# A change to a kernel

A Trainium2 kernel in Tile. Each change is traced through the code before it is run; then its result is given, and at the end why.

## The inputs

From the reference program:

~~~python
D_MODEL = 1024
BATCH = 1
SEQ = 2048
DEPTH = 1
CTX_LEN = 256
GRID_W = 64
RET_HEADS = 4
RET_DK = 128
RET_DV = 128
RET_CHUNK = 128
RET_W = RET_HEADS * RET_DV
RET_SCALE = RET_DK ** -0.5
ATT_HEADS = 8
ATT_KV_HEADS = 2
ATT_GROUP = ATT_HEADS // ATT_KV_HEADS
ATT_HD = 64
ATT_W = ATT_HEADS * ATT_HD
ATT_SCALE = ATT_HD ** -0.5
Q_BLOCK = 128
MIX_W = RET_W + ATT_W
D_FF = 4 * D_MODEL
ROPE_BASE = 10000.0
EPS = 1e-6
RQ_OFF = 0
RK_OFF = RQ_OFF + RET_HEADS * RET_DK
RV_OFF = RK_OFF + RET_HEADS * RET_DK
RG_OFF = RV_OFF + RET_W
AQ_OFF = RG_OFF + RET_W
AK_OFF = AQ_OFF + ATT_W
AV_OFF = AK_OFF + ATT_KV_HEADS * ATT_HD
D_IN = AV_OFF + ATT_KV_HEADS * ATT_HD
SPLIT_IDX = [RK_OFF, RV_OFF, RG_OFF, AQ_OFF, AK_OFF, AV_OFF]
kernel_name = "hybrid_retention_gqa_dit_layer"
_drawn_inputs = setup_inputs
def setup_inputs(seed: int = 0) -> dict:
    key = jax.random.key(seed)
    ks = jax.random.split(key, 17)
    f32 = jnp.float32
    nrm = lambda k, shape, s: jax.random.normal(k, shape, f32) * s
    base_rate = -(5.0 + jnp.arange(RET_HEADS, dtype=f32)) * np.float32(np.log(2.0))
    return {
        "x": nrm(ks[0], (BATCH, SEQ, D_MODEL), 1.0),
        "c": nrm(ks[1], (BATCH, D_MODEL), 1.0),
        "ctx": nrm(ks[2], (BATCH, CTX_LEN, D_MODEL), 1.0),
        "c_ctx": nrm(ks[3], (D_MODEL,), 1.0),
        "w_mod": nrm(ks[4], (DEPTH, D_MODEL, 6 * D_MODEL), 0.01),
        "b_mod": nrm(ks[5], (DEPTH, 6 * D_MODEL), 0.02),
        "norm1_g": 1.0 + nrm(ks[6], (DEPTH, D_MODEL), 0.02),
        "norm2_g": 1.0 + nrm(ks[7], (DEPTH, D_MODEL), 0.02),
        "w_in": nrm(ks[8], (DEPTH, D_MODEL, D_IN), D_MODEL ** -0.5),
        "w_out": nrm(ks[9], (DEPTH, MIX_W, D_MODEL), MIX_W ** -0.5),
        "ret_log_rate": base_rate[None, None, :] + nrm(ks[10], (DEPTH, 2, RET_HEADS), 0.05),
        "ret_gn_g": 1.0 + nrm(ks[11], (DEPTH, RET_W), 0.02),
        "q_norm_g": 1.0 + nrm(ks[12], (DEPTH, ATT_HD), 0.02),
        "k_norm_g": 1.0 + nrm(ks[13], (DEPTH, ATT_HD), 0.02),
        "w_ff1": nrm(ks[14], (DEPTH, D_MODEL, D_FF), D_MODEL ** -0.5),
        "w_ff2": nrm(ks[15], (DEPTH, D_FF, D_MODEL), D_FF ** -0.5),
        "final_norm_g": 1.0 + nrm(ks[16], (D_MODEL,), 0.02),
    }
def setup_inputs(seed=0):
    import zlib
    import numpy as np
    out = dict(_drawn_inputs(seed))
    spreads = {}
    factors = {'ctx': 4.538,
     'c_ctx': 7.475,
     'norm1_g': 8.0,
     'norm2_g': 8.0,
     'ret_gn_g': 8.0,
     'q_norm_g': 8.0,
     'k_norm_g': 8.0,
     'final_norm_g': 2.86}
    for name, (base, spread) in spreads.items():
        noise = np.random.default_rng([zlib.crc32(name.encode()), seed]).standard_normal(out[name].shape)
        drawn = base * np.exp(spread * noise) if base else spread * noise
        out[name] = jnp.asarray(drawn.astype(out[name].dtype))
    for name, factor in factors.items():
        out[name] = (out[name] * factor).astype(out[name].dtype)
    return out
~~~

## The kernel

This version passes the check below. Parts that the changes do not touch are left out, as marked.

~~~python
import math
from contextlib import ExitStack
import numpy as np
import concourse.bass as bass
import concourse.tile as tile
from concourse import mybir
from concourse._compat import with_exitstack
from concourse.masks import make_identity
F32 = mybir.dt.float32
F32R = mybir.dt.float32r
F16 = mybir.dt.float16
BF16 = mybir.dt.bfloat16
# ... lines 13 to 15 left out
AX = mybir.AxisListType
PSUM = bass.MemoryType.PSUM
DRAM = bass.MemoryType.DRAM
P = 128
D = 1024
KT = D // P
SEQ = 2048
CTX = 256
NT = SEQ // P
# ... lines 25 to 28 left out
HD = 64
DFF = 4096
EPS = 1e-6
# ... lines 32 to 36 left out
C_RQ, C_RK, C_RV, C_RG, C_AQ, C_AKV = 0, 512, 1024, 1536, 2048, 2560
# ... lines 38 to 42 left out
def layer_kernel(ctx: ExitStack, tc: tile.TileContext, a: dict, out: bass.AP):
    nc = tc.nc
    mm = nc.tensor.matmul
    const = ctx.enter_context(tc.tile_pool(name="const", bufs=1, reuse_waits="tile"))
# ... lines 47 to 49 left out
    def split(hi, lo, src, eng=None):
        nc.scalar.activation(hi, src, AF.Copy)
        (eng or nc.vector).tensor_tensor(lo, src, f32(hi), op=ALU.subtract)
    def split16(hi, lo, src, eng=None):
        nc.scalar.activation(hi, src, AF.Copy)
        (eng or nc.vector).tensor_tensor(lo, src, hi, op=ALU.subtract)
    half = const.tile([P, 8], F32, name="half")
    nc.gpsimd.memset(half, -0.5)
    def rsqrt(pool, src, n, scale, tag):
        v, y = (pool.tile([P, 8], F32, name=f"r{x}_{tag}", tag=f"r{x}")[:, :n] for x in "vy")
        nc.gpsimd.tensor_scalar(v, src, scale, EPS, op0=ALU.mult, op1=ALU.add)
        nc.gpsimd.tensor_tensor(y, v, half[:, :n], op=ALU.pow)
        return y
    def scratch(name, n, shape, dtype=F32):
        return [dram.tile(shape, dtype, name=f"{name}{i}", tag=f"{name}{i}") for i in range(n)]
    rk_d = scratch("rk", NK, [P, 512])
    rv_d = scratch("rv", NK, [P, 512])
    rg_d = scratch("rg", NT, [P, 512])
    aq_d = scratch("aq", NT, [P, 2, 4, P], F16)
    qt_d = scratch("qt", NT, [P, 512])
    kt_d = scratch("kt", NT, [P, 512])
    av_d = dram.tile([P, 2, NK, HD], F32, name="av", tag="av")
    sf_d = scratch("sf", NT, [P, 512])
    vm_d = dram.tile([P], F32, name="vm", tag="vm")
    sm_d = dram.tile([P, 6], F32, name="smd", tag="smd")
# ... lines 75 to 81 stand in the diff
    s1 = const.tile([P, 2, KT], F32, name="s1")
    a2 = const.tile([P, KT], F32, name="a2")
    s2 = const.tile([P, KT], F32, name="s2")
# ... lines 85 to 91 stand in the diff
        nc.vector.tensor_scalar_max(x, x, 1e-15)
        nc.vector.tensor_single_scalar(x.bitcast(I32), x.bitcast(I32), 0x7F800000, op=ALU.bitwise_and)
    keep = ctx.enter_context(ExitStack())
    kp = keep.enter_context(tc.tile_pool(name="kp", bufs=1, reuse_waits="tile"))
    ks = kp.tile([P, 2, NK * P], F16, name="ks")
    wv = kp.tile([P, 2, NK, VW + 1], F16, name="wv")
# ... lines 98 to 101 left out
    class Group:
        def __init__(self, n, t, g):
            self.n, self.t, self.g = n, t, g
            self.p, self.hi, self.lo, self.s, self.m = {}, {}, {}, {}, {}
        def load(self, pool=None, tag="qr", bufs=4):
            self.qr = (pool or qp).tile([P, 2, 4, P], F16, name="qr", tag=tag, bufs=bufs)
# ... lines 108 to 124 left out
        def maximum(self, i):
            h, r = i // 9, i % 9
            m = self.m.pop(i)
            if r < 8:
                src, dst = m, self.nm[:, h, r // 4, r % 4 : r % 4 + 1]
            else:
                src, dst = m.rearrange("p (e k) -> p e k", e=2), self.nm[:, h, :, 4]
# ... lines 132 to 137 left out
        def turn(self):
# ... lines 139 to 143 left out
        def rows2(self):
            lo = self.qr[96:, 1]
# ... lines 146 to 156 left out
        def cast(self, j):
            hi = self.hi[j] = pp.tile([P, 2, 512], F16, name="phi", tag="phi")
            nc.scalar.activation(hi, self.p[j], AF.Copy)
        def low(self, j, i=None):
            if i in (None, 0):
                self.lo[j] = pp.tile([P, 2, 512], F16, name="plo", tag="plo")
            lo, p, hi = self.lo[j], self.p[j], self.hi[j]
# ... lines 164 to 167 left out
        def values(self, j):
# ... lines 169 to 172 left out
            hi, lo = self.hi.pop(j), self.lo.pop(j)
# ... lines 174 to 188 left out
        def combine(self, ats):
            if self.g == 0:
                ats[self.t] = room_tile("ma")
            at = ats[self.t][:, 4 * HD * self.g : 4 * HD * (self.g + 1)]
# ... lines 193 to 197 left out
    with ExitStack() as st:
        xp = st.enter_context(tc.tile_pool(name="xp", bufs=4, reuse_waits="tile"))
        tp = st.enter_context(tc.tile_pool(name="tp", bufs=2, reuse_waits="tile"))
        hp = st.enter_context(tc.tile_pool(name="hp", bufs=6, reuse_waits="tile"))
        wp = st.enter_context(tc.tile_pool(name="wp", bufs=6, reuse_waits="tile"))
        sg = st.enter_context(tc.tile_pool(name="sg", bufs=3, reuse_waits="tile"))
        op = st.enter_context(tc.tile_pool(name="op", bufs=2, reuse_waits="tile"))
        sm = st.enter_context(tc.tile_pool(name="sm", bufs=3, reuse_waits="tile"))
        one = st.enter_context(tc.tile_pool(name="one", bufs=1, reuse_waits="tile"))
        psM = st.enter_context(tc.tile_pool(name="psM", bufs=1, space=PSUM, reuse_waits="tile"))
        psT = st.enter_context(tc.tile_pool(name="psT", bufs=2, space=PSUM, reuse_waits="tile"))
        psO = st.enter_context(tc.tile_pool(name="psO", bufs=5, space=PSUM, reuse_waits="tile"))
# ... lines 210 to 226 left out
            def __init__(self, q, b):
                self.q, self.w = q, {}
                self.b = b[:, q % 2 * self.W : (q % 2 + 1) * self.W]
# ... lines 230 to 267 left out
            def add(i, k):
                w = x.pop((i, k))
                if k == 0:
                    x["acc"] = one.tile([P, 512], F32, name="macc", tag="mb")
                for r in range(2):
                    c, acc = cc[:, k + r, :1], x["acc"]
                    if k + r == 0:
                        nc.vector.tensor_scalar_mul(acc, w[:, r], c)
                    else:
                        nc.vector.scalar_tensor_tensor(acc, w[:, r], c, acc, op0=ALU.mult, op1=ALU.add)
                if (i, k) != (1, KT - 2):
                    load(*((i, k + 2) if k + 2 < KT else (1, 0)))
# ... lines 280 to 282 left out
                    x["ps"] = psM.tile([P, 512], F32, name="mps", tag="mps")
# ... lines 284 to 314 left out
            ss = sm.tile([P, k], F32, name="ss", tag=f"ss{k}", bufs=2)
# ... lines 316 to 319 left out
                junk = tp.tile([P, D], BF16, name="junk", tag="junk", bufs=1)
# ... lines 321 to 356 left out
            hi = wp.tile([P, 2, 512], F32R, name="whi", tag="whi")
            lo = wp.tile([P, 2, 512], F32R, name="wlo", tag="wlo")
# ... lines 359 to 362 left out
        g2 = one.tile([P, 2, 2, HD], F32, name="g2")
# ... lines 364 to 380 left out
            t1 = op.tile([P, 512], F32, name="t1", tag="t1")
            t2 = op.tile([P, 512], F32, name="t2", tag="t2")
# ... lines 383 to 409 left out
        later = []
        def post(col, kind, i, ps):
# ... lines 412 to 419 left out
                y = op.tile([P, 512], F32, name="ys", tag="ys")
# ... lines 421 to 446 left out
                y = op.tile([P, 512], F32, name="ys", tag="ys")
# ... lines 448 to 457 left out
                y = op.tile([P, 512], F32, name="ys", tag="ys")
# ... lines 459 to 472 left out
            else:
# ... lines 474 to 489 left out
                def turn(kn=kn):
# ... lines 491 to 495 left out
        def value_parts():
# ... lines 497 to 513 left out
            def scale():
# ... lines 515 to 539 left out
        def ff_scales():
            x = {}
            def spread():
                w = xp.tile([P, D], F32, name="fs", tag="x", bufs=6)
# ... lines 544 to 558 left out
            def scales():
                b = x["b"] = sm.tile([P, 16], F32, name="fsb", tag="fsb", bufs=1)
                nc.vector.tensor_reduce(
                    b[:, 10:16], x["m"].rearrange("p (q a) -> p a q", a=6), axis=AX.X, op=ALU.max
                )
                nc.vector.tensor_copy(b[:, :4], b[:, 10:14])
                w1, w2, ma, ms, h, c = (b[:, i : i + 1] for i in range(6))
                nc.vector.scalar_tensor_tensor(h, ma, 32.0, ms, op0=ALU.mult, op1=ALU.add)
                nc.vector.tensor_scalar_mul(h, h, 1.001)
                nc.vector.tensor_tensor(c, ma, ms, op=ALU.add)
                nc.vector.scalar_tensor_tensor(c, w1, 1025.0, c, op0=ALU.mult, op1=ALU.mult)
                for v in (w1, w2, h, c):
                    binade(v)
                nc.vector.reciprocal(b[:, 6:7], h)
                nc.vector.tensor_scalar_mul(b[:, 6:7], b[:, 6:7], 4096.0)
                for v in (a2, s2):
                    nc.vector.tensor_scalar_mul(v, v, b[:, 6:7])
                nc.vector.reciprocal(sc1, w1)
                nc.vector.tensor_scalar_mul(sc1, sc1, 4096.0)
                nc.vector.reciprocal(b[:, 7:8], c)
# ... lines 579 to 593 stand in the diff
                nc.vector.tensor_reduce(m, g, axis=AX.X, op=ALU.max, apply_absolute_value=True)
                for v in (w, y, m):
                    binade(v)
                nc.vector.tensor_scalar_mul(y, y, 2.0**-10)
                nc.vector.tensor_tensor(gns[:, 0:1], y, y, op=ALU.mult)
# ... lines 599 to 602 left out
                nc.vector.reciprocal(t, sco)
                for i, v in enumerate((y, inv)):
                    h = xp.tile([P, D], F32, name="fh", tag="x", bufs=6)
                    nc.vector.tensor_scalar(h, g, t, v, op0=ALU.mult, op1=ALU.mult)
                    nc.sync.dma_start(g1_d[i].unsqueeze(0), h[:1])
            return [spread, scales, output_scales]
        def decay_tables():
            x = {}
            def load():
                x["rel"] = xp.tile([P, 4, P], F32, name="rel", tag="x", bufs=6)
                nc.sync.dma_start(x["rel"], a["rel"])
                w = x["w"] = xp.tile([P, D], F32, name="dw", tag="x", bufs=6)
                nc.sync.dma_start(w[:, :8], a["ret_log_rate"][0].rearrange("a b -> (a b)").partition_broadcast(P))
                nc.sync.dma_start(w[:, 8:10], a["pos"])
            def rates():
                w = x["w"]
                lr, u, w1, ln, z, zz, lg, big = (w[:, 8 * i : 8 * i + 8] for i in (0, 2, 3, 4, 5, 6, 7, 8))
# ... lines 620 to 648 left out
            def rest():
# ... lines 650 to 667 left out
        def products(ps, h, w, width, ks):
            hi, lo = h
            for k in ks:
                wh, wl = (x[:, k % 2, :width] for x in w[k // 2])
# ... lines 672 to 674 left out
        def start():
# ... lines 676 to 678 left out
            pairs = [load_x(G[i : i + 2]) for i in range(0, len(G), 2)]
            hs, w, begun, raw = new_h(G), [], {}, []
# ... lines 681 to 720 left out
        hs, w, begun = start()
# ... lines 722 to 779 left out
        for fn in later:
            fn()
    attn = ctx.enter_context(ExitStack())
    side = ctx.enter_context(ExitStack())
    def pool(stack, name, bufs=1, **kw):
        return stack.enter_context(tc.tile_pool(name=name, bufs=bufs, reuse_waits="tile", **kw))
# ... lines 786 to 791 left out
    sm = pool(side, "sm2", 3, side="right")
    xp = pool(side, "wx", 2, side="right")
    banks = ctx.enter_context(ExitStack())
# ... lines 795 to 810 left out
    def bank(i, shape=(P, 4, P)):
        return psX.tile(list(shape), F32, name=f"bank{i}", tag=f"bank{i}")
    events = {}
    def on(k, phase, fn, *args):
        events.setdefault((k, phase), []).append((fn, args))
    def run(k, phase):
        for fn, args in events.pop((k, phase), ()):
# ... lines 818 to 823 left out
        while what not in settled:
            link()
    def rsqrt_chain(src, n, scale, tag, chain=chain, eps=EPS):
        v, y = (sm.tile([P, n], F32, name=f"c{x}_{tag}", tag=f"c{x}_{tag}") for x in "vy")
        chain.append(lambda: nc.gpsimd.tensor_scalar(v, src, scale, eps, op0=ALU.mult, op1=ALU.add))
        chain.append(lambda: nc.gpsimd.tensor_tensor(y, v, half[:, :n], op=ALU.pow))
        return y
# ... lines 831 to 868 left out
    def room_tile(tag, dtype=F32, shape=(P, 512)):
        return rp.tile(list(shape), dtype, name=tag, tag=tag, bufs=BUFS.get(tag, 1))
# ... lines 871 to 911 left out
            nc.vector.tensor_tensor(new("at", c), x.pop(("ps", c)), dT, op=ALU.mult)
# ... lines 913 to 944 left out
            nc.gpsimd.tensor_tensor(o, o, x["gate", c], op=ALU.mult)
# ... lines 946 to 988 left out
    rest = []
    def rest_steps(n):
        for _ in range(min(n, len(rest))):
            fn, *args = rest.pop(0)
            fn(*args)
# ... lines 994 to 998 left out
        def fetch(k, n):
            w = xp.tile([P, 2, 512], F32, name="wos", tag="xr", bufs=3)
            src = a["w_out"][0, k * P : (k + 2) * P, n * 512 : (n + 1) * 512]
            nc.sync.dma_start(w, src.rearrange("(k p) n -> p k n", p=P))
            w_[k, n], w_[k + 1, n] = w[:, 0], w[:, 1]
        def gate(k, n):
            g = w_["g", k // 4][:, n * 512 : (n + 1) * 512]
            nc.gpsimd.tensor_tensor(w_[k, n], w_[k, n], g, op=ALU.mult)
        def part(k, n, i):
            c = slice(n * 512, (n + 1) * 512)
            if i == 0:
                nc.scalar.activation(wo[:, k, 0, c], w_[k, n], AF.Copy)
            else:
                nc.vector.tensor_tensor(wo[:, k, 1, c], w_[k, n], wo[:, k, 0, c], op=ALU.subtract)
# ... lines 1013 to 1023 left out
    def output_tile(t, k, last):
# ... lines 1025 to 1032 left out
                nc.tensor.transpose(y["ps"][:, q], src[:, q * P : (q + 1) * P], ident)
        def part(w, i):
            y[w, i] = room_tile(w + "hl"[i], F16, (P, 4, P))
            if i == 0:
                nc.scalar.activation(y[w, 0], y["ps"], AF.Copy)
            else:
                nc.vector.tensor_tensor(y[w, 1], y["ps"], y[w, 0], op=ALU.subtract)
        def product(n, k):
# ... lines 1041 to 1043 left out
            hi, lo = y[w, 0][:, k % 4], y[w, 1][:, k % 4]
            wh, wl = (wo[:, k, i, n * 512 : (n + 1) * 512] for i in range(2))
# ... lines 1046 to 1048 left out
        def add(n):
            c = slice(n * 512, (n + 1) * 512)
            xc = y["x"][:, c]
            nc.vector.scalar_tensor_tensor(xc, y["acc", n], sco, xc, op0=ALU.mult, op1=ALU.add)
        def square(n):
            if n == 0:
                y["ss"] = sm.tile([P, 2], F32, name="ss", tag="ss")
            c = slice(n * 512, (n + 1) * 512)
            junk = xp.tile([P, 512], F32, name="junk", tag="u")
            nc.scalar.activation(junk, y["x"][:, c], AF.Square, accum_out=y["ss"][:, n : n + 1])
        def store_x():
            nc.sync.dma_start(x1_d[t], y["x"])
        def root():
            ss = y["ss"]
# ... lines 1063 to 1071 left out
                nc.tensor.transpose(y["ps"][:, i], y["x"][:, (4 * q + i) * P : (4 * q + i + 1) * P], ident)
# ... lines 1073 to 1075 left out
            nc.vector.tensor_tensor(u, y["ps"], bc(a2[:, s].unsqueeze(2), [P, 4, P]), op=ALU.mult)
# ... lines 1077 to 1092 left out
        for j, at in enumerate(places):
# ... lines 1094 to 1096 left out
        made = k + places[15] + 1
# ... lines 1098 to 1100 left out
        on(made + 1, "late", root)
        on(made + 4, "late", norm)
        if last:
            for q in range(2):
                rest.extend([(f, q) for f in (transpose_x, modulate, shift_, store_h)])
            return made, made + 5
        for q in range(2):
            at = k + (31 if t == 1 else 27) + q
            on(at, "pe", transpose_x, q)
            on(at + 1, "early", modulate, q)
            on(at + 1, "late", shift_, q)
            on(at + 2, "dma", store_h, q)
        return made, at + 3
    halves = [list(range(NT - 1, NT // 2 - 1, -1)), list(range(NT // 2 - 1, -1, -1))]
    def h_pair(hf, j):
        x = {}
        def fetch(g):
            w = xp.tile([P, KT, P], F32, name="hb", tag="hb", bufs=2)
            nc.sync.dma_start(w, h2_d[halves[hf][j + 4 * g]])
            x[f"b1{g + 1}"], x[f"b2{g + 1}"] = w[:, :4], w[:, 4:]
        def add(to, p, q, at=None):
# ... lines 1122 to 1141 stand in the diff
    done = attention()
    retention(24)
    output_weights(44)
    for n, t in enumerate(range(NT - 1, -1, -1)):
        made_at, last = output_tile(t, R0 + 43 + RF * n, n == NT - 1)
        if t in halves[0][4:]:
# ... lines 1148 to 1342 stand in the diff
                run(k, phase)
# ... lines 1344 to 1437 stand in the diff
    def freqs(n):
        return (np.float32(10000.0) ** (-np.arange(n, dtype=f) / f(n))).astype(f)
    ang = (t[:, None] * freqs(64)).astype(f)
    c, s = np.cos(ang).astype(f), np.sin(ang).astype(f)
    ret = np.stack([np.concatenate([c, c], 1), np.concatenate([-s, s], 1)], 1)
    row = np.repeat(np.arange(SEQ // 64, dtype=f), 64)
    col = np.tile(np.arange(64, dtype=f), SEQ // 64)
# ... lines 1445 to 1482 left out
~~~

## The check

Each version is built for the chip and then run in the instruction-level simulator with its race detector on. The run must end, and the outputs must be finite and agree with the reference within bounds. A version can fail by a data race, a semaphore race, a deadlock, NaN or inf, wrong values, a read of memory that it has not written, or a refusal by the build. The simulator fills memory that was never written with NaN and refuses most reads of bytes that still belong to an earlier tile. Tile gives a tile its slot at its first write; tiles of one tag take their slots in the order in which the code first writes them, while other ready work may be reordered; a deadlock over slots is found when the kernel is built.

## Change 1, to the kernel above

~~~diff
--- before.py
+++ after.py
@@ -75,7 +75,9 @@
     g1_d = [dram.tile([D], F32, name=f"g1d{i}", tag=f"g1d{i}") for i in range(2)]
     h2_d = scratch("h2", NT, [P, KT, P])
     x1_d = scratch("x1", NT, [P, D])
-    hf_d = [scratch(f"hf{i}", 7, [P, 2, 4, 512], F16) for i in range(2)]
+    hf_d = scratch("hf", 7, [P, 2, 4, 512], F16)
+    u_d = [scratch(f"u{i}", 2, [4, P, 4, 4, P]) for i in range(4)]
+    wf_d = [scratch(f"wf{i}", 7, [P, 4, 2, 512], F16) for i in range(4)]
     gs_d = dram.tile([D], F32, name="gs", tag="gs")
     gate_d = [dram.tile([D], F32, name=f"gate{r}", tag=f"gate{r}") for r in range(2)]
     a1 = const.tile([P, 2, KT], F32, name="a1")
@@ -85,7 +87,7 @@
     wmx = const.tile([P, 88], F32, name="wmx")
     sc1 = const.tile([P, 1], F32, name="sc1")
     scu = const.tile([P, 1], F32, name="scu")
-    sc2 = const.tile([P, 1], F32, name="sc2")
+    scw = const.tile([P, 1], F32, name="scw")
     gns = const.tile([P, 2], F32, name="gns")
     sco = const.tile([P, 1], F32, name="sco")
     def binade(x):
@@ -579,15 +581,13 @@
                 nc.vector.tensor_scalar_mul(b[:, 7:8], b[:, 7:8], 64.0)
                 nc.vector.tensor_tensor(scu, h, w1, op=ALU.mult)
                 nc.vector.scalar_tensor_tensor(scu, scu, 2.0**-24, b[:, 7:8], op0=ALU.mult, op1=ALU.mult)
-                g, m = x["g", 1], b[:, 8:9]
-                nc.vector.tensor_reduce(m, g, axis=AX.X, op=ALU.max, apply_absolute_value=True)
-                binade(m)
-                nc.vector.scalar_tensor_tensor(w2, m, 2.0, w2, op0=ALU.mult, op1=ALU.mult)
-                nc.vector.reciprocal(m, w2)
-                nc.vector.tensor_scalar(g, g, m, 8192.0, op0=ALU.mult, op1=ALU.mult)
+                nc.vector.reciprocal(scw, w2)
+                nc.vector.tensor_scalar_mul(scw, scw, 4096.0)
+                g, t = x["g", 1], b[:, 8:9]
+                nc.vector.tensor_tensor(t, c, c, op=ALU.mult)
+                nc.vector.tensor_scalar_mul(t, t, 2.0**-24)
+                nc.vector.tensor_scalar(g, g, t, w2, op0=ALU.mult, op1=ALU.mult)
                 nc.sync.dma_start(gs_d.unsqueeze(0), g[:1])
-                nc.vector.tensor_tensor(sc2, c, c, op=ALU.mult)
-                nc.vector.scalar_tensor_tensor(sc2, sc2, 2.0**-25, w2, op0=ALU.mult, op1=ALU.mult)
             def output_scales():
                 b, g = x["b"], x["g", 0]
                 w, y, m, t = (b[:, i : i + 1] for i in (14, 15, 8, 9))
@@ -1122,20 +1122,24 @@
             x[to] = x[at] if at else xp.tile([P, 4, P], F32, name="hs", tag="hu", bufs=3)
             nc.gpsimd.tensor_tensor(x[to], x[p], x[q], op=ALU.subtract)
         def form(i, w):
+            if hf == 1:
+                f = hs[1, i][:, :, :, j * P : (j + 1) * P]
+                split16(f[:, 0], f[:, 1], x[w], nc.gpsimd if i % 2 else nc.vector)
+                return
             f = xp.tile([P, 2, 4, P], F16, name="hp", tag="hp", bufs=2)
             split16(f[:, 0], f[:, 1], x[w], nc.gpsimd)
             x["made"] = i, f
         def store():
             if "made" in x:
                 i, f = x.pop("made")
-                nc.sync.dma_start(hf_d[hf][i][:, :, :, j * P : (j + 1) * P], f)
+                nc.sync.dma_start(hf_d[i][:, :, :, j * P : (j + 1) * P], f)
         steps = [(fetch, 0), (fetch, 1), (add, "t1", "b12", "b11"), (form, 0, "b11"), (add, "t2", "b22", "t1")]
         steps += [(form, 5, "t1"), (add, "t3", "b22", "b12", "b12"), (form, 1, "t2"), (add, "t4", "b21", "t2", "t1")]
         steps += [(form, 3, "b21"), (form, 2, "t3"), (form, 6, "b22"), (form, 4, "t4")]
         def step(fn, *at):
             store()
             fn(*at)
-        return [lambda at=at: step(*at) for at in steps] + [store]
+        return [lambda at=at: step(*at) for at in steps] + [store] * (hf == 0)
     for i in range(3):
         on(18 + i, "begin", more_keys, 0, i)
         on(26 + 4 * i, "late", more_keys, 1, i)
@@ -1148,195 +1152,355 @@
             for i, step in enumerate(h_pair(0, 11 - t)):
                 on(last + (2 + i if i < 2 else 4 + 2 * i), "dma" if i < 2 else "late", step)
     FB = 256
-    NF = FB // P
     NB = DFF // FB
-    NM = NT // 2
-    ff = {}
+    AHEAD = 6
+    ITEMS = [(b, (0,)) for b in range(AHEAD)] + [(b, (0, 1)) for b in range(AHEAD, NB)]
+    ITEMS += [(b, (1,)) for b in range(AHEAD)]
+    PLACE = {b % NB: ((b - AHEAD) // 4, (b - AHEAD) % 4) for b in range(AHEAD, AHEAD + NB)}
+    ff = {"job": 0}
     early_ff = ctx.enter_context(ExitStack())
     late_ff = ctx.enter_context(ExitStack())
+    class Ring:
+        def __init__(self, *slots):
+            self.slots, self.n = [], 0
+            for slot in slots:
+                self.extend(*slot)
+        def extend(self, pool, tag, n):
+            self.slots += [(pool, tag, n)] * n
+            self.n = 0
+        def tile(self, shape, dtype, name):
+            pool, tag, n = self.slots[self.n % len(self.slots)]
+            self.n += 1
+            return pool.tile(list(shape), dtype, name=name, tag=tag, bufs=n)
+    hs = {}
     def open_early():
         attn.close()
         keep.close()
-        ff["h"] = pool(early_ff, "fh", 7)
-        ff["w1"] = pool(early_ff, "fw", 7)
-        ff["r"] = pool(early_ff, "fr")
-        ff["ps1"] = pool(early_ff, "fp1", 4, space=PSUM)
+        ff["h"] = [pool(early_ff, "fh0", 7)]
+        ff["w"] = Ring((pool(early_ff, "fw"), "w", 7))
+        ff["r"] = Ring((pool(early_ff, "fr"), "r", 6))
+        ff["ps"] = Ring((pool(early_ff, "fp1", space=PSUM), "p", 4))
     def open_late():
         room.close()
-        ff["w2"] = pool(late_ff, "fw2", 4, side="right")
-        ff["s"] = pool(late_ff, "fs", 4, side="right")
-        ff["up"] = pool(late_ff, "fq", 6, side="right")
-        ff["a"] = pool(late_ff, "fa", 8, side="right")
-        ff["x"] = pool(late_ff, "fx", 1, side="right")
+        ff["h"].append(pool(late_ff, "fh1", 7, side="right"))
+        ff["w"].extend(pool(late_ff, "fw2", side="right"), "w", 3)
+        ff["r"].extend(pool(late_ff, "fr2", side="right"), "r", 5)
+        ff["ps"].extend(pool(late_ff, "fp2", space=PSUM), "p", 2)
         ff["sm"] = pool(late_ff, "fsm", 2, side="right")
-        ff["ps2"] = [pool(late_ff, "fp2", 2, space=PSUM)]
         one = pool(late_ff, "f1", 1, side="right")
         ff["g2"] = one.tile([P, D], F32, name="g2b")
         nc.sync.dma_start(ff["g2"], gs_d.partition_broadcast(P))
         ff["fg"] = one.tile([P, D], F32, name="fgb")
         nc.sync.dma_start(ff["fg"], a["final_norm_g"].partition_broadcast(P))
-    raw1, w1, w2, hs = {}, {}, {}, {}
-    def fetch_w1(b):
-        f0 = b % NB * FB
+        for i in range(7):
+            hs[1, i] = ff["h"][1].tile([P, 2, 4, 512], F16, name="hf", tag="hf")
+    raw1, w1 = {}, {}
+    def fetch_w1(n):
+        if n >= len(ITEMS):
+            return
+        f0 = ITEMS[n][0] * FB
         for i in range(2):
             w = xp.tile([P, D], F32, name="w1r", tag="xr", bufs=3).rearrange("p (k n) -> p k n", k=4)
             src = a["w_ff1"][0, i * 512 : (i + 1) * 512, f0 : f0 + FB]
             nc.sync.dma_start(w, src.rearrange("(k p) n -> p k n", p=P))
             for j in range(2):
-                raw1[b, f"a{j + 1}{i + 1}"] = w[:, :, j * P : (j + 1) * P]
-    def sum_w1(b, to, x, y, op):
-        s = raw1[b, to] = xp.tile([P, 4, P], F32, name="w1s", tag="w1s", bufs=4)
-        nc.gpsimd.tensor_tensor(s, raw1[b, x], raw1[b, y], op=op)
+                raw1[n, f"a{j + 1}{i + 1}"] = w[:, :, j * P : (j + 1) * P]
+    def sum_w1(n, to, x, y, op):
+        if n < len(ITEMS):
+            s = raw1[n, to] = xp.tile([P, 4, P], F32, name="w1s", tag="w1s", bufs=4)
+            nc.gpsimd.tensor_tensor(s, raw1[n, x], raw1[n, y], op=op)
     SUMS1 = [("s1", "a21", "a22", ALU.add), ("s2", "s1", "a11", ALU.subtract)]
     SUMS1 += [("s3", "a11", "a21", ALU.subtract), ("s4", "a12", "s2", ALU.subtract)]
     FORMS1 = ["a11", "s2", "s3", "a12", "a22", "s1", "s4"]
-    def form_w1(b, i):
-        w = w1[b, i] = ff["w1"].tile([P, 2, 4, P], F16, name="w1f", tag="w1f")
-        src = raw1[b, FORMS1[i]]
-        nc.scalar.activation(w[:, 0], src, AF.Copy, scale=sc1)
-        nc.vector.scalar_tensor_tensor(w[:, 1], src, sc1, w[:, 0], op0=ALU.mult, op1=ALU.subtract)
-    queue2 = [(b, i, n) for b in range(2 * NB) for i in range(NF) for n in range(2)]
-    fetched, made = [], []
-    first2 = {}
-    def fetch_first():
-        for i in range(NF):
-            first2[i] = xp.tile([P, D], F32, name="w2r", tag="hb", bufs=2)
-            nc.sync.dma_start(first2[i], a["w_ff2"][0, i * P : (i + 1) * P, :])
-        for n in range(2):
-            first2["g", n] = xp.tile([P, 512], F32, name="g2h", tag="hu", bufs=3)
-            nc.sync.dma_start(first2["g", n], gs_d[n * 512 : (n + 1) * 512].partition_broadcast(P))
-    def gate_first(i, n):
-        w = first2[i][:, n * 512 : (n + 1) * 512]
-        nc.gpsimd.tensor_tensor(w, w, first2["g", n], op=ALU.mult)
-    def fetch_w2():
-        if len(fetched) < 2 * NF:
-            fetched.append(None)
-        elif len(fetched) < len(queue2):
-            b, i, n = queue2[len(fetched)]
-            f0 = b % NB * FB
-            w = ff["s"].tile([P, 512], F32, name="ws", tag="ws")
-            c = slice(n * 512, (n + 1) * 512)
-            nc.sync.dma_start(w, a["w_ff2"][0, f0 + i * P : f0 + (i + 1) * P, c])
-            fetched.append(w)
-    def make_w2(ahead=2):
-        if len(made) == len(queue2):
-            return
-        while len(fetched) < min(len(made) + 1 + ahead, len(queue2)):
-            fetch_w2()
-        b, i, n = queue2[len(made)]
-        c = slice(n * 512, (n + 1) * 512)
-        w = fetched[len(made)] if b else first2[i][:, c]
-        made.append(None)
-        if n == 0:
-            w2[b, i] = [ff["w2"].tile([P, D], F16, name=f"w2{x}", tag=f"w2{x}") for x in ("hi", "lo")]
-        hi, lo = w2[b, i]
-        if b:
-            nc.gpsimd.tensor_tensor(w, w, ff["g2"][:, c], op=ALU.mult)
-        split16(hi[:, c], lo[:, c], w)
-    def fetch_h(hf, i):
-        h = hs[i] = ff["h"].tile([P, 2, 4, 512], F16, name="hf", tag="hf")
-        nc.sync.dma_start(h, hf_d[hf][i])
-    us, pu = {}, {}
-    accs = []
-    def up_part(b, i, k):
+    def form_w1(n, i):
+        if n < len(ITEMS):
+            w = w1[n, i] = ff["w"].tile([P, 2, 4, P], F16, "w1f")
+            src = raw1.pop((n, FORMS1[i])) if i > 2 else raw1[n, FORMS1[i]]
+            nc.scalar.activation(w[:, 0], src, AF.Copy, scale=sc1)
+            nc.vector.scalar_tensor_tensor(w[:, 1], src, sc1, w[:, 0], op0=ALU.mult, op1=ALU.subtract)
+    def fetch_h(i):
+        h = hs[0, i] = ff["h"][0].tile([P, 2, 4, 512], F16, name="hf", tag="hf")
+        nc.sync.dma_start(h, hf_d[i])
+    pu = {}
+    stores = []
+    def up_part(n, i, hf, k):
         if k == 0:
-            pu[i] = ff["ps1"].tile([P, 512], F32, name="pu", tag="pu")
-        whi, wlo = (w1[b, i][:, x, k] for x in range(2))
-        hi, lo = (hs[i][:, x, k] for x in range(2))
-        mm(pu[i], whi, hi, start=k == 0, stop=False)
-        mm(pu[i], whi, lo, start=False, stop=False)
-        mm(pu[i], wlo, hi, start=False, stop=k == 3)
-    def new_r(name):
-        return ff["r"].tile([P, 512], F32, name=name, tag="v" if name == "v" else "r", bufs=1 if name == "v" else 5)
-    rs = {}
-    def relu(f, tg):
-        r = rs[f, tg]
-        nc.scalar.activation(r, r, AF.Relu, scale=scu)
-        nc.gpsimd.tensor_tensor(r, r, r, op=ALU.mult)
-    def up_split(f, tg):
-        us[f, tg] = [ff["up"].tile([P, 512], F16, name=f"u{x}", tag=f"u{x}") for x in ("hi", "lo")]
-        split16(*us[f, tg], rs.pop((f, tg)))
-    def up_out(i):
-        ps = pu.pop(i)
+            pu[hf, i] = ff["ps"].tile([P, 512], F32, "pu")
+        whi, wlo = (w1[n, i][:, x, k] for x in range(2))
+        hi, lo = (hs[hf, i][:, x, k] for x in range(2))
+        mm(pu[hf, i], whi, hi, start=k == 0, stop=False)
+        mm(pu[hf, i], whi, lo, start=False, stop=False)
+        mm(pu[hf, i], wlo, hi, start=False, stop=k == 3)
+    def up_out(n, i, hf):
+        ps = pu.pop((hf, i))
+        def new_r():
+            return ff["r"].tile([P, 512], F32, "r")
         def add(to, x):
             nc.vector.tensor_tensor(to, ps, x, op=ALU.add)
             return to
+        def done(r, f, tg):
+            nc.scalar.activation(r, r, AF.Relu, scale=scu)
+            nc.gpsimd.tensor_tensor(r, r, r, op=ALU.mult)
+            stores.append((ff["job"], ITEMS[n][0], hf, 2 * tg + f, r))
         if i == 0:
-            pu["v"] = new_r("v")
-            nc.scalar.activation(pu["v"], ps, AF.Copy)
+            pu[hf, "v"] = new_r()
+            nc.scalar.activation(pu[hf, "v"], ps, AF.Copy)
         elif i == 1:
-            pu["q"] = add(new_r("q"), pu["v"])
+            pu[hf, "q"] = add(new_r(), pu[hf, "v"])
         elif i == 2:
-            rs[1, 0] = add(new_r("w"), pu["q"])
+            pu[hf, "w"] = add(new_r(), pu[hf, "q"])
         elif i == 3:
-            rs[0, 0] = add(new_r("r"), pu["v"])
-            relu(0, 0)
+            done(add(new_r(), pu[hf, "v"]), 0, 0)
         elif i == 4:
-            pu["w"] = rs[1, 0]
-            rs[1, 0] = add(new_r("r"), pu["w"])
-            relu(1, 0)
+            done(add(new_r(), pu[hf, "w"]), 1, 0)
         elif i == 5:
-            rs[1, 1] = add(pu["w"], pu["w"])
-            relu(1, 1)
-            add(pu["q"], pu["q"])
+            done(add(pu[hf, "w"], pu[hf, "w"]), 1, 1)
+            add(pu[hf, "q"], pu[hf, "q"])
         elif i == 6:
-            rs[0, 1] = add(pu["q"], pu["q"])
-            relu(0, 1)
-    SPLIT_AFTER = {4: (0, 0), 5: (1, 0), 7: (1, 1), 10: (0, 1)}
-    FORMS_AT = [(0, 0), (1, 0), (3, 0), (5, 0)]
-    def down(b, m, n, acc):
-        c = slice(n * 512, (n + 1) * 512)
-        ps = ff["ps2"][(2 * m + n) // 2 % len(ff["ps2"])].tile([P, 512], F32, name="pd", tag="pd")
-        for f in range(NF):
-            uh, ul = (x[:, m % 4 * P : (m % 4 + 1) * P] for x in us[b, f, m // 4])
-            wh, wl = (x[:, c] for x in w2[b, f])
-            mm(ps, uh, wh, start=f == 0, stop=False)
-            mm(ps, uh, wl, start=False, stop=False)
-            mm(ps, ul, wh, start=False, stop=f == NF - 1)
-        nc.vector.scalar_tensor_tensor(acc[:, c], ps, sc2, acc[:, c], op0=ALU.mult, op1=ALU.add)
-    def load_acc(t):
-        acc = ff["a"].tile([P, D], F32, name="acc", tag="acc")
-        nc.sync.dma_start(acc, x1_d[t])
-        return acc
-    def square(acc, ss):
-        junk = ff["x"].tile([P, D], BF16, name="junk", tag="junk")
-        nc.scalar.activation(junk[:, : acc.shape[1]], acc, AF.Square, accum_out=ss)
-    def finish(t, acc, r, spread=False, c=slice(0, D)):
-        def whole():
-            nc.vector.scalar_tensor_tensor(acc[:, c], acc[:, c], r, ff["fg"][:, c], op0=ALU.mult, op1=ALU.mult)
-        def part():
-            nc.scalar.activation(acc[:, c], acc[:, c], AF.Copy, scale=r)
-            nc.gpsimd.tensor_tensor(acc[:, c], acc[:, c], ff["fg"][:, c], op=ALU.mult)
+            done(add(pu[hf, "q"], pu[hf, "q"]), 0, 1)
+    def store_u():
+        _, b, hf, blk, r = stores.pop(0)
+        rd, slot = PLACE[b]
+        dst = u_d[rd][hf][:, :, blk, slot].rearrange("q p t -> p q t")
+        nc.sync.dma_start(dst, r.rearrange("p (q t) -> p q t", q=4))
+    def w2_steps(b):
+        x = {}
+        rd, slot = PLACE[b]
+        def fetch(f):
+            w = xp.tile([P, D], F32, name="w2r", tag="hb", bufs=2)
+            nc.sync.dma_start(w, a["w_ff2"][0, b * FB + f * P : b * FB + (f + 1) * P, :])
+            x[f"b{f + 1}1"], x[f"b{f + 1}2"] = w[:, :512], w[:, 512:]
+        def add(to, p, q, at=None):
+            x[to] = x[at] if at else xp.tile([P, 512], F32, name="w2s", tag="hu", bufs=3)
+            nc.gpsimd.tensor_tensor(x[to], x[p], x[q], op=ALU.subtract)
+        def form(i, w):
+            f = xp.tile([P, 2, 512], F16, name="w2f", tag="hp", bufs=2)
+            nc.scalar.activation(f[:, 0], x[w], AF.Copy, scale=scw)
+            nc.vector.scalar_tensor_tensor(f[:, 1], x[w], scw, f[:, 0], op0=ALU.mult, op1=ALU.subtract)
+            x["made"] = i, f
         def store():
-            nc.sync.dma_start(out[0, t * P : (t + 1) * P, c], acc[:, c])
-        return [part if spread else whole, store]
+            if "made" in x:
+                i, f = x.pop("made")
+                nc.sync.dma_start(wf_d[rd][i][:, slot], f)
+        steps = [(add, "t1", "b12", "b11"), (form, 0, "b11"), (add, "t2", "b22", "t1")]
+        steps += [(form, 5, "t1"), (add, "t3", "b22", "b12", "b12"), (form, 2, "t2"), (add, "t4", "b21", "t2", "t1")]
+        steps += [(form, 1, "b21"), (form, 3, "t3"), (form, 6, "b22"), (form, 4, "t4")]
+        def step(fn, *at):
+            store()
+            fn(*at)
+        return [lambda f=f: fetch(f) for f in range(2)] + [lambda at=at: step(*at) for at in steps] + [store]
     def prelude(k0):
         on(k0 - 8, "dma", fetch_w1, 0)
         on(k0 - 2, "late", sum_w1, 0, *SUMS1[0])
         on(k0 - 1, "late", sum_w1, 0, *SUMS1[1])
         on(k0, "begin", open_early)
         for i in range(7):
-            on(k0 + i // 2, "dma", fetch_h, 0, i)
+            on(k0 + i // 2, "dma", fetch_h, i)
             on(k0 + 2 + 2 * i, "late", form_w1, 0, i)
         on(k0, "late", sum_w1, 0, *SUMS1[2])
         on(k0 + 3, "late", sum_w1, 0, *SUMS1[3])
         on(k0 + 16, "dma", fetch_w1, 1)
-        on(k0 + 18, "dma", fetch_first)
-        for i in range(NF):
-            for n in range(2):
-                on(k0 + 27 + 2 * i + n, "late", gate_first, i, n)
         for i in range(4):
             for k in range(4):
-                on(k0 + 14 + 4 * i + k, "pe", up_part, 0, i, k)
-            on(k0 + 17 + 4 * i, "late", up_out, i)
-            on(k0 + 24 + 2 * i, "late", sum_w1, 1, *SUMS1[i])
-    def up_split_of(b, f, tg):
-        up_split(f, tg)
-        us[b, f, tg] = us.pop((f, tg))
+                on(k0 + 14 + 4 * i + k, "pe", up_part, 0, i, 0, k)
+            on(k0 + 17 + 4 * i, "late", up_out, 0, i, 0)
+            on(k0 + 20 + 2 * i, "late", sum_w1, 1, *SUMS1[i])
+            on(k0 + 22 + 3 * i, "late", form_w1, 1, i)
     on(made_at + 1, "begin", open_late)
     prelude(done)
     PHASES = ("begin", "scores", "piece", "maximum", "early", "exp", "cast", "low", "chain", "pe", "values")
     PHASES += ("late", "dma")
+    def up_jobs():
+        pairs = [step for j in range(4) for step in h_pair(1, j)]
+        later = [step for b in PLACE for step in w2_steps(b)]
+        owed = 0.0
+        for n, (b, halves_) in enumerate(ITEMS):
+            both = len(halves_) == 2
+            if 1 in halves_:
+                rest_steps(len(rest))
+                while pairs:
+                    pairs.pop(0)()
+            last0 = max(m for m, (_, h) in enumerate(ITEMS) if 0 in h)
+            for i in range(4 if n == 0 else 0, 7):
+                for hf in halves_:
+                    for k in range(4):
+                        up_part(n, i, hf, k)
+                    ff["job"] += 1
+                    while stores and stores[0][0] < ff["job"] - 1:
+                        store_u()
+                    if hf == halves_[-1]:
+                        if n > 0 and i < 4:
+                            sum_w1(n + 1, *SUMS1[i])
+                        if n > 0 or i > 3:
+                            form_w1(n + 1, i)
+                        if i == 4:
+                            fetch_w1(n + 2)
+                    up_out(n, i, hf)
+                    if rest:
+                        rest_steps(2)
+                    elif pairs:
+                        pairs.pop(0)()
+                        if pairs and i % 2:
+                            pairs.pop(0)()
+                    elif later and n > AHEAD - 1:
+                        owed += 1.5
+                        while later and owed >= 1:
+                            owed -= 1
+                            later.pop(0)()
+                    if n == last0 + 1:
+                        fetch_w2(0, i)
+                    if n == len(ITEMS) - 1:
+                        prepare(0, i - 1)
+            if n == len(ITEMS) - 2:
+                assert not later, len(later)
+                for blk in RAW:
+                    fetch_u(0, blk)
+                fetch_y(0)
+        while later:
+            later.pop(0)()
+        while stores:
+            store_u()
+        prepare(0, 6)
+    PAIRS = [(rd, hf, q) for rd in range(4) for hf in range(2) for q in range(4)]
+    RAW = (2, 3, 0, 1)
+    NAMES = ("a11", "a12", "a21", "a22")
+    FORMS2 = ("a11", "a12", "s2", "s3", "a22", "s1", "s4")
+    w2, uf, raw2, ys = {}, {}, {}, {}
+    rings = {}
+    def fetch_w2(rd, i):
+        w = w2[rd, i] = ff["h"][rd % 2].tile([P, 4, 2, 512], F16, name="w2", tag="hf")
+        nc.sync.dma_start(w, wf_d[rd][i])
+    def fetch_u(p, blk):
+        if p < len(PAIRS):
+            rd, hf, q = PAIRS[p]
+            if "raw" not in rings:
+                rings["raw"] = Ring((xp, "w1s", 4), (xp, "hu", 3))
+                rings["sum"] = Ring((xp, "hp", 2), (xp, "u", 2))
+                rings["y"] = Ring((xp, "xr", 3), (xp, "hb", 2))
+            w = raw2[p, NAMES[blk]] = rings["raw"].tile([P, 4, P], F32, "ur")
+            nc.sync.dma_start(w, u_d[rd][hf][q, :, blk])
+    def tiles_of(p):
+        _, hf, q = PAIRS[p]
+        return halves[hf][q], halves[hf][q + 4]
+    def fetch_y(p):
+        if p < len(PAIRS):
+            for g, t in enumerate(tiles_of(p)):
+                y = ys[p, g] = rings["y"].tile([P, D], F32, "y")
+                nc.sync.dma_start(y, x1_d[t])
+    def sum_u(p, to, x, y, op, at=None):
+        s = raw2[p, to] = raw2[p, at] if at else rings["sum"].tile([P, 4, P], F32, "us")
+        nc.gpsimd.tensor_tensor(s, raw2[p, x], raw2[p, y], op=op)
+    def prepare(p, i):
+        if p >= len(PAIRS) or i < 0:
+            return
+        if i == 0:
+            sum_u(p, "s1", "a21", "a22", ALU.add)
+            sum_u(p, "s2", "s1", "a11", ALU.subtract)
+        if i == 1:
+            sum_u(p, "s3", "a11", "a21", ALU.subtract, "a21")
+        if i == 3:
+            sum_u(p, "s4", "a12", "s2", ALU.subtract, "s2")
+        u = uf[p, i] = ff["w"].tile([P, 2, 4, P], F16, "uf")
+        split16(u[:, 0], u[:, 1], raw2[p, FORMS2[i]])
+    def down(p, i):
+        rd = PAIRS[p][0]
+        ps = pu[i] = ff["ps"].tile([P, 512], F32, "pd")
+        u, w = uf.pop((p, i)), w2[rd, i]
+        for b in range(4):
+            mm(ps, u[:, 0, b], w[:, b, 0], start=b == 0, stop=False)
+            mm(ps, u[:, 0, b], w[:, b, 1], start=False, stop=False)
+            mm(ps, u[:, 1, b], w[:, b, 0], start=False, stop=b == 3)
+    xs_ = {}
+    gates = []
+    def down_out(p, i):
+        ps = pu.pop(i)
+        def add(x, to=None):
+            to = to if to is not None else ff["r"].tile([P, 512], F32, "d")
+            nc.vector.tensor_tensor(to, ps, xs_[x], op=ALU.add)
+            return to
+        if i == 0:
+            xs_["x"] = ff["r"].tile([P, 512], F32, "d")
+            nc.scalar.activation(xs_["x"], ps, AF.Copy)
+        elif i == 1:
+            gates.append((p, 0, 0, add("x")))
+        elif i == 2:
+            xs_["u2"] = add("x")
+        elif i == 3:
+            xs_["u3"] = add("u2")
+        elif i == 4:
+            gates.append((p, 1, 0, add("u3")))
+        elif i == 5:
+            gates.append((p, 1, 1, add("u3", xs_["u3"])))
+            add("u2", xs_["u2"])
+        elif i == 6:
+            gates.append((p, 0, 1, add("u2", xs_["u2"])))
+    sums = {}
+    def gate(fast=False):
+        p, g, n, c = gates.pop(0)
+        s = slice(n * 512, (n + 1) * 512)
+        y = ys[p, g][:, s]
+        eng = nc.vector if fast else nc.gpsimd
+        eng.tensor_tensor(c, c, ff["g2"][:, s], op=ALU.mult)
+        eng.tensor_tensor(y, y, c, op=ALU.add)
+        if PAIRS[p][0] < 3:
+            if (g, n) in ((1, 1), (0, 1)):
+                written.append((p, g))
+            return
+        if n == 0:
+            sums[p, g] = ff["sm"].tile([P, 2], F32, name="ss", tag=f"ss{g}")
+        junk = xp.tile([P, 512], F32, name="junk", tag="u", bufs=2)
+        nc.scalar.activation(junk, y, AF.Square, accum_out=sums[p, g][:, n : n + 1])
+        if n == 1:
+            ending(p, g)
+    written = []
+    def write():
+        p, g = written.pop(0)
+        nc.sync.dma_start(x1_d[tiles_of(p)[g]], ys.pop((p, g)))
+    def ending(p, g):
+        ss, y, t = sums.pop((p, g)), ys.pop((p, g)), tiles_of(p)[g]
+        rest.append((lambda: nc.vector.tensor_tensor(ss[:, :1], ss[:, :1], ss[:, 1:], op=ALU.add),))
+        steps = []
+        r = rsqrt_chain(ss[:, :1], 1, 1.0 / D, "e", steps)
+        rest.extend((step,) for step in steps)
+        def whole(c):
+            nc.vector.scalar_tensor_tensor(y[:, c], y[:, c], r, ff["fg"][:, c], op0=ALU.mult, op1=ALU.mult)
+        def store(c):
+            nc.sync.dma_start(out[0, t * P : (t + 1) * P, c], y[:, c])
+        if p == len(PAIRS) - 1:
+            for i in range(2):
+                c = slice(i * 512, (i + 1) * 512)
+                rest.extend([(whole, c), (store, c)])
+        else:
+            c = slice(0, D)
+            rest.extend([(whole, c), (lambda: None,), (store, c)])
+    def down_jobs():
+        for i in range(7):
+            fetch_w2(1, i)
+        for blk in RAW:
+            fetch_u(1, blk)
+        for p, (rd, hf, q) in enumerate(PAIRS):
+            final = p == len(PAIRS) - 1
+            for i in range(7):
+                down(p, i)
+                prepare(p + 1, i)
+                if i in (2, 3, 4, 5):
+                    fetch_u(p + 2, RAW[i - 2])
+                if i == 3:
+                    fetch_y(p + 1)
+                rest_steps(2)
+                while gates and not final:
+                    gate()
+                down_out(p, i)
+                if final:
+                    while gates:
+                        gate(i > 4)
+                if written and i in (1, 2):
+                    write()
+                if (hf, q) == (1, 3) and rd in (0, 1):
+                    fetch_w2(rd + 2, i)
+        while gates:
+            gate(True)
+        rest_steps(len(rest))
     with tc.manual_schedule():
         for k in range(min(events)[0], max(made_at + 1, last) + 1):
             for phase in PHASES:
@@ -1344,94 +1508,8 @@
                 if phase in ("maximum", "low", "late"):
                     link()
         assert not events and not chain
-        def roots(ss, ms):
-            steps = []
-            r = rsqrt_chain(ss[:, ms[0] : ms[-1] + 1], len(ms), 1.0 / D, f"e{len(ms)}", steps)
-            rest.extend((step,) for step in steps)
-            return {m: r[:, i : i + 1] for i, m in enumerate(ms)}
-        def ending(ss, ms):
-            r = roots(ss, ms)
-            def fetch(m):
-                accs[m] = load_acc(halves[1][m])
-            for m in ms:
-                rest.extend((step,) for step in finish(halves[0][m], accs[m], r[m]))
-            rest.extend((lambda: None,) for _ in range(4))
-            rest.extend((fetch, m) for m in ms)
-        def last_ending(ss, m):
-            if m == NM - 1:
-                nc.vector.tensor_tensor(ss[:, m : m + 1], ss[:, m : m + 1], ss[:, m + 1 :], op=ALU.add)
-            ms = {2: range(3), 4: (3, 4), 6: (5, 6), 7: (7,)}[m]
-            r = roots(ss, ms)
-            how = [(i, i == 4, slice(0, D)) for i in ms]
-            c = [slice(i * D // 2, (i + 1) * D // 2) for i in range(2)]
-            if m >= NM - 2:
-                how = [*how[:-1], (m, m < NM - 1, c[0]), (m, False, c[1])]
-            steps = [finish(halves[1][i], accs[i], r[i], spread, c) for i, spread, c in how]
-            rest.extend((step,) for steps in zip(*steps) for step in steps)
-        pairs = [step for j in range(4) for step in h_pair(1, j)]
-        LATE = (6, 7)
-        for i in range(4 * NF):
-            fetch_w2()
-        for b in range(2 * NB):
-            turn, final = b == NB - 1, b == 2 * NB - 1
-            if turn or final:
-                ss = ff["sm"].tile([P, NM + 1], F32, name="ss", tag="ss")
-            jobs = [("up", i) for i in range(7) if b or i > 3]
-            if b:
-                jobs += [("down", b - 1, m, n) for m in LATE for n in range(2)]
-            jobs += [("down", b, m, n) for m in range(NM) for n in range(2) if final or m not in LATE]
-            for i, (what, *at) in enumerate(jobs, 0 if b else 4):
-                if what == "up":
-                    for k in range(4):
-                        up_part(b, i, k)
-                    if b < 2 * NB - 1:
-                        if i < 4:
-                            sum_w1(b + 1, *SUMS1[i])
-                        if i < 3 or b == 0:
-                            form_w1(b + 1, i if b else i - 4)
-                    up_out(i)
-                    if i in SPLIT_AFTER:
-                        up_split_of(b, *SPLIT_AFTER[i])
-                    if b == 0:
-                        accs.extend(load_acc(t) for t in halves[0][2 * i - 8 : 2 * i - 6])
-                        for _ in range(2 if i == 4 else 1):
-                            make_w2(0)
-                    if turn:
-                        fetch_h(1, i)
-                    rest_steps(len(rest) if final else 4 if b else (0, 2, 2)[i - 4])
-                    continue
-                bb, m, n = at
-                if b == 0 and i == 7:
-                    accs.extend(load_acc(t) for t in halves[0][6:])
-                down(bb, m, n, accs[m])
-                if i in SPLIT_AFTER:
-                    up_split_of(b, *SPLIT_AFTER[i])
-                if final and m == NM - 1 and bb == b:
-                    square(accs[m][:, n * 512 : (n + 1) * 512], ss[:, m + n : m + n + 1])
-                if b < 2 * NB - 1 and (m, n) in FORMS_AT and bb == b:
-                    form_w1(b + 1, FORMS_AT.index((m, n)) + 3)
-                if bb == b and (m, n) == (2, 0) and b < 2 * NB - 2:
-                    fetch_w1(b + 2)
-                rest_steps((6 if m <= 5 else 2) if final else 3 if b else 1)
-                if pairs and b and n == 0:
-                    pairs.pop(0)()
-                if n == 1 and (b == NB and bb < b or turn and bb == b):
-                    square(accs[m], ss[:, m : m + 1])
-                    if m % 2:
-                        ending(ss, (m - 1, m))
-                if n == 0 or bb < b:
-                    continue
-                if m in (1, 2, 3, 4):
-                    make_w2()
-                if final and m < NM - 1:
-                    square(accs[m], ss[:, m : m + 1])
-                if final and m in (2, 4, 6, 7):
-                    last_ending(ss, m)
-            if b == 0:
-                banks.close()
-                ff["ps2"].append(pool(late_ff, "fp3", 2, space=PSUM))
-        assert not pairs
-        rest_steps(len(rest))
+        up_jobs()
+        down_jobs()
 def _constants():
     f = np.float32
     t = np.arange(SEQ, dtype=f)
~~~

### Trace

1. The hunks, in order.
 - DRAM scratch: `hf_d` becomes one list of 7. New are `u_d` (4 rounds x 2 halves, `[4, P, 4, 4, P]` F32) and `wf_d` (4 x 7, `[P, 4, 2, 512]` F16).
 - Constants: `sc2` becomes `scw`.
 - `scales`: the `w_ff2` scale moves into `scw`, and `gs_d` now carries gate * c² * 2^-24 * w2.
 - `h_pair`: half 1 writes SBUF tiles `hs[1, i]` directly; half 0 still goes through `hf_d`.
 - Pools: `Ring` objects over tags `w` (7+3), `r` (6+5), `p` (4+2), `hf` (7 and 7).
 - FF body: 22 up items, stores of u, `w2_steps`, then 32 down pairs with rings over `xp` tags `w1s`/`hu`, `hp`/`u` and `xr`/`hb`. The former loop and `banks.close()` go.

2. Scales. The up result is true*64/c through `scu`; squared it is true²*4096/c². Weights carry 4096/w2. The product needs c²*w2*2^-24, and `tensor_scalar(g, g, t, w2, ...)` with `t` = c²*2^-24 supplies exactly that. `scw` values stay below 8192 and Winograd sums of four terms below 32768, inside fp16. Column 8 of `b` is rewritten by `output_scales` before use there. This closes.

3. Placement. `PLACE` runs b = 6..21 mod 16: round 0 holds 6–9, round 1 10–13, round 2 14, 15, 0, 1, round 3 2–5. Every (round, slot) is filled once. `store_u` writes `u_d[rd][hf][:, :, blk, slot]` as `[p, q, t]` with blk = 2*tg+f; `fetch_u` reads `[q, :, blk]` as `[P, 4, P]` under `NAMES`, so a12 is (tg 0, f 1). Shapes agree.

4. Winograd in `down`. i=0 gives P1, i=1 c11 = P1+a12*b21, i=2 U2 = P1+s2*t2, i=3 U3 = U2+s3*t3, i=4 c21 = U3+a22*(b21-t2), i=5 c22 = U3+s1*t1 and U2 += s1*t1, i=6 c12 = U2+s4*b22. `w2_steps` forms those under indices 0, 5, 2, 1, 3, 6, 4. The algebra closes.

5. Are all `wf_d` blocks written before they are read? `later` holds 16*14 = 224 steps. Items 6 to 15 make 14 calls each at 1.5, so 210; item 16 gives 10.5 more, and item 17 ends it. `assert not later` stands at item 20. `fetch_w2(0, i)` at item 16 needs the first 56 steps. Closed. The `fh0` slot of `hs[0, i]` is last read at item 15.

6. Ring `r` in the up phase. Both halves allocate v0 v1 q0 q1 w0 w1 and four results, 10 per item over 11 slots. q0 is finished at job 13, stored at job 15, and its slot goes to q1 of the next item at job 18. Single items take 5 per 7 jobs, looser. The reset `self.n = 0` after the prelude sends r4 to `fr`, which has six slots and four tiles taken. Closed.

7. Ring `w`. From item 2 on, w1[n, i] with i up to 3 is replaced ten allocations later by w1[n+1, i+3], after `up_part(n, i)`. The last, uf[0, 6], replaces w1[21, 3]. Closed. PSUM: 4+2 banks are used, with `pu` evacuated right after each group; the banks in `banks` are merely kept open, and the former `fp3` pair is gone.

8. Space in the FF phase: 56+56 (h), 14+6 (w), 12+10 (r), 8 (`f1`), xp 12+8+8+6+4+4 = 42, in all 204 KiB, against about 202 KiB by the same sum for the former pools. The remaining small tiles of `const` and the side pools are partly left out, so the exact total against about 208 KiB cannot be formed.

9. Ring `raw`: 7 slots, 4 fetches per pair. `fetch_u(0, blk)` at the end of item 20 takes `w1s` after `form_w1(21, 6)` has read s4. In the steady state `RAW` at i = 2..5 follows the form steps: the names of p+1 retire as `prepare(p+1, i)` goes by. At i=2 in pair p, a21 and a22 of p+2 take slots while 4 of p+1 are live, making 6 of 7; at i=4 a11 of p+2 follows the forming of a11, a12 and s3. No obstacle.

10. Ring `sum`: `Ring((xp, "hp", 2), (xp, "u", 2))`. Each pair takes two tiles, s1 and s2 (s3 reuses a21, s4 reuses s2). So even pairs take both `hp` slots and odd pairs both `u` slots. Does anything else use `u` meanwhile? `gate` does, in round 3: `junk = xp.tile([P, 512], F32, name="junk", tag="u", bufs=2)`.

11. Follow pair 24, the first with rd = 3. At i=0, `prepare(25, 0)` writes s1 and s2 of pair 25 into the two `u` slots. s1 is still to be read as `FORMS2[5]` at i=5; s2 becomes s4 at i=3 and is read as `FORMS2[6]` at i=6. At i=1 `down_out` appends gate (24, 0, 0). At i=2 `while gates and not final: gate()` pops it, and since `PAIRS[p][0] < 3` is false it reaches the Square activation into `junk`.

12. Is a `u` slot free there? Both hold pair 25's tiles, whose last readers are `split16` at i=5 and i=6, issued later. Those are ScalarE Copy activations (with a VectorE subtract); `junk` is also written by ScalarE. The Trainium skill's PSUM page says the ScalarE queue is strict FIFO. In the written order the Square waits for a release that only later ScalarE instructions can give: a cycle. The block runs under `tc.manual_schedule()`, so the order is taken as written. Rounds 0 to 2 escape because `gate` returns before `junk`.

13. Ring `y` in round 3: 3 `xr` + 2 `hb`, two tiles per pair. `ending` has six steps per tile, two popped per job. The tile (p-1, 0) enters `rest` at i=0 of pair p behind (p-1, 1), so its store falls at i=5, yet `fetch_y(p+1)` runs at i=3. At p=27, (26, 0), (27, 1) and (28, 0) are live in `xr`, and (28, 1), index 57, again needs `xr`. Its load is issued on SP ahead of the store that frees (26, 0). A second cycle of the same kind, later.

14. Could reordering save it? If the builder moved pair 25's splits ahead of the blocked Square, no data dependency would stop them; how freely `manual_schedule` reorders is not shown. Its name and the hand-placed phases point to fixed order.

15. Forecast: numerics, indices and the up phase hold. The `u` slots at pair 24, i=2 come first: two live sum tiles, and a third tile whose writer stands before their last readers on ScalarE. The `xr` cycle follows. The build should find a deadlock over slots; the unformed space total is the lesser risk.

Verdict before the run: it deadlocks (chance of passing: 12 in 100).

### Result

The version deadlocked.

~~~text
DeadlockException: Deadlock detected!
Tile ur_30056 (needed by I-30057, InstDMACopy from kernel.py::1381) is waiting for a slot of tag 'w1s' of pool 'wx' (bufs=4); all of that tag's slots are held by ur_29832, ur_29856, ur_30012, ur_30036.
Tile junk_29990 (needed by I-29991, InstActivation from kernel.py::1452) is waiting for a slot of tag 'u' of pool 'wx' (bufs=2); all of that tag's slots are held by us_29938, us_29940.
Tile pd_30139 (needed by I-30140, InstMatmult from kernel.py::1410) is waiting for a slot of tag 'p' of pool 'fp1' (bufs=4); all of that tag's slots are held by pd_29995, pd_30020, pd_30040, pd_30118.
If the tiles on a line above must be live at the same time, raise bufs= for their tag or give some of them another tag.
  line 1557, in kernel: with tile.TileContext(nc, schedule_with_timeline_sim=True) as tc:
~~~

## Trying a fix

Steps 10 to 12 found it: `junk_29990` waits for tag 'u', held by `us_29938` and `us_29940`, s1 and s2 of pair 25. The 'w1s' and 'p' lines follow from it. Squares can overwrite the spent `c`; step 13's `y` cycle is cured by a later `fetch_y`.

~~~diff
--- before.py
+++ after.py
@@ -1449,6 +1449,5 @@
         if n == 0:
             sums[p, g] = ff["sm"].tile([P, 2], F32, name="ss", tag=f"ss{g}")
-        junk = xp.tile([P, 512], F32, name="junk", tag="u", bufs=2)
-        nc.scalar.activation(junk, y, AF.Square, accum_out=sums[p, g][:, n : n + 1])
+        nc.scalar.activation(c, y, AF.Square, accum_out=sums[p, g][:, n : n + 1])
         if n == 1:
             ending(p, g)
@@ -1486,5 +1485,5 @@
                 if i in (2, 3, 4, 5):
                     fetch_u(p + 2, RAW[i - 2])
-                if i == 3:
+                if i == 6:
                     fetch_y(p + 1)
                 rest_steps(2)
~~~

The Square needs no new slot: `c` was last read by the add into `y`, and its ring slot returns only 11 tiles later. The store of (p-1, 0) falls at i=5, before the load at i=6, and the first gate on the new tiles comes at i=2 of the next pair. No space is added. What remains is the unproved space total, a race or wrong values that the deadlock hid; the trace's algebra holds, so passing is likelier. Chance of passing: 77 in 100.

The patched version passed the check.

The run confirms that the build completes and that numbers and races hold; the patched version was not run on a chip. The Square now overwrites the spent `c`, so the contested slot is no longer asked for: the patch cures the fault. It gives up three jobs of lead for the `y` loads, in rounds 0 to 2 as well, where step 13's cycle does not arise. The `fetch_y` hunk was not tested alone. One sentence of the try does not hold for the last pair: there `gate` runs after `down_out` in the same job, so the first gate on its tiles comes at i=1. Its loads are still issued before that, at i=6 of pair 30.

## Why change 1 failed

A tile keeps its slot until its last use, read or write, by Tile's rule. If that reader is written behind an instruction of the same engine that waits for the slot, and the written order is fixed, as under `tc.manual_schedule()` here, neither can go. That ScalarE runs in strict FIFO order is from the Trainium skill's PSUM page. Before the change `junk` had its own pool, `fx`, in the FF phase, and no long-lived tile shared its tag.

On a chip. The build stops while the instructions are being ordered, so no program exists and nothing reaches a chip.

The trace in hindsight. The forecast was right, by the real cause. Steps 10 to 12 decided it.

Step 9 is false where it says "at i=2 a21 and a22 of p+2 take slots while 4 of p+1 are live, making 6 of 7". Only a21 is fetched at i=2, a22 at i=3; a11 is finished by then, so 3 of p+1 are live, making 4 of 7. Step 1 also lists `hf` among the `Ring` tags; it is two plain pools in the list `ff["h"]`, which changes nothing here.

Step 14 left open how freely `manual_schedule` reorders; the result settles that no reordering rescued this version. Step 13's second cycle recounts correctly, but no run showed it: the first build stopped at pair 24, and in the patched version (26, 0) is stored at i=5 of pair 27, before the load at i=6. Step 8's doubt about space is settled for the patched version, which was built with the same pools.

To carry over. When a tag of scratch tiles is handed to a ring as spare slots, list every other use of that tag and check, at each iteration where that use runs, whether the ring's live tiles already fill it while their last readers come later on the same engine, or depend through other engines on the use that waits.
